# Two-layer trunk: spatial gating mixer, retention mixer, squared-ReLU feed-forwards, final norm

A Trainium2 kernel in Tile, and a series of changes to it. Each change is traced through the code, then its result is given.

The kernel keeps the residual stream transposed in eight `xT` chunks and runs a list of `steps`, most of them multiplying one prepared weight piece. All weights but `a_w_s` are loaded by DMA into `raw` tiles and split into a high part on ScalarE and a low part on VectorE, so that each product with them is built from three matmuls in PSUM, mostly by `mm3`. Most evacuations are generators: `launch` starts them, `advance()` moves each pending one a stage further in later steps, and `refill()` prepares weight pieces ahead of use. The statistics of the norms ahead of the mixers and feed-forwards are summed in `state["ssq"]`, and a VectorE Newton iteration turns them into `r4` and `rbc`, which scale matmul outputs afterwards. Tracked dependencies and the slot counts of the tags order the engines, with ten `big` slots shared by all large intermediates.

## The inputs

The reference program's inputs, by name, type and shape:

~~~text
x: float32 [1, 512, 1024]
norm_mix_g: float32 [2, 1024]
norm_ffn_g: float32 [2, 1024]
a_w_in: float32 [1, 1024, 4096]
a_b_in: float32 [1, 4096]
a_v_norm_g: float32 [1, 2048]
a_w_s: float32 [1, 8, 128, 128]
a_b_s: float32 [1, 8, 128]
a_w_out: float32 [1, 2048, 1024]
b_w_in: float32 [1, 1024, 6144]
b_head_norm_g: float32 [1, 2048]
b_w_out: float32 [1, 2048, 1024]
mlp_w1: float32 [2, 1024, 4096]
mlp_w2: float32 [2, 4096, 1024]
final_norm_g: float32 [1024]
~~~

## The kernel

This version passes the check below.

~~~python
from contextlib import ExitStack
import numpy as np
import concourse.bass as bass
import concourse.tile as tile
from concourse import bass_utils, mybir
from concourse.masks import make_identity
from concourse._compat import with_exitstack
F32 = mybir.dt.float32
F32R = mybir.dt.float32r
I32 = mybir.dt.int32
AF = mybir.ActivationFunctionType
ALU = mybir.AluOpType
PSUM = bass.MemoryType.PSUM
P = 128
T = 512
D = 1024
KD = D // P
NT = T // P
FF = 4096
GW = 2048
H = 4
DK = 256
DV = 512
EPS = 1e-6
GELU_C = 0.7978845608028654
GELU_K = 0.044715
class Raw:
    def __init__(self, src, parts=1):
        self.src, self.parts, self.tile, self.done = src, parts, None, 0
class Piece:
    def __init__(self, raw, view, shape):
        self.raw, self.view, self.shape = raw, view, shape
        self.hi = self.lo = None
def pieces_f(w, rows, cols):
    out = []
    for c in range(cols[0], cols[1], 256):
        raw = Raw(w[rows[0] : rows[1], c : c + 256].rearrange("(k p) n -> p k n", p=P))
        for i in range(2):
            out.append(Piece(raw, (slice(None), slice(None), slice(i * P, (i + 1) * P)), [P, 8, P]))
    return out
def pieces_t(w, rows, cols, parts=1):
    out = []
    for r in range(rows[0], rows[1], 512):
        raw = Raw(w[r : r + 512, cols[0] : cols[1]].rearrange("(k p) n -> p k n", p=P), parts)
        for i in range(2):
            out.append(Piece(raw, (slice(None), slice(2 * i, 2 * i + 2), slice(None)), [P, 2, 512]))
    return out
def pieces_o(w, rows, cols):
    out = []
    for c in range(cols[0], cols[1], 512):
        raw = Raw(w[rows[0] : rows[1], c : c + 512].rearrange("(k p) n -> p k n", p=P))
        for i in range(2):
            out.append(Piece(raw, (slice(None), slice(None), slice(i * 256, (i + 1) * 256)), [P, 4, 256]))
    return out
@with_exitstack
def trunk(ctx, tc, x, norm_mix_g, norm_ffn_g, a_w_in, a_b_in, a_v_norm_g, a_w_s, a_b_s, a_w_out,
          b_w_in, b_head_norm_g, b_w_out, mlp_w1, mlp_w2, final_norm_g, trig, decay, out):
    nc = tc.nc
    ctx.enter_context(tc.manual_schedule())
    keep = ctx.enter_context(tc.tile_pool(name="keep", bufs=1))
    wts = ctx.enter_context(tc.tile_pool(name="wts", bufs=3))
    bigp = ctx.enter_context(tc.tile_pool(name="bigp", bufs=10))
    work = ctx.enter_context(tc.tile_pool(name="work", bufs=2))
    psum = ctx.enter_context(tc.tile_pool(name="psum", bufs=6, space=PSUM))
    RAW_BUFS, LOOK = 2, 3
    def big(shape, dt, name):
        return bigp.tile(shape, dt, tag="big", name=name)
    def tmp(name, tag, bufs=2):
        return work.tile([P, T], F32, tag=tag, name=name, bufs=bufs)
    def zt(name):
        return tmp(name, "z", 4)
    def z2t(name):
        return tmp(name, "z2", 4)
    def acc(name):
        return psum.tile([P, 512], F32, tag="acc", name=name, bufs=6)
    def mis(name):
        return psum.tile([P, 512], F32, tag="mis", name=name, bufs=2)
    def f32(ap):
        return ap.bitcast(F32)
    xT = [keep.tile([P, T], F32, name=f"xT{k}") for k in range(KD)]
    hH = [keep.tile([P, T], F32R, name=f"hH{k}") for k in range(KD)]
    hL = [keep.tile([P, T], F32R, name=f"hL{k}") for k in range(KD)]
    ident = keep.tile([P, P], F32, name="ident")
    onesr = keep.tile([P, P], F32R, name="onesr")
    rows = keep.tile([P, P], F32, name="rows")
    gT = keep.tile([P, 80], F32, name="gT")
    wide = keep.tile([P, D], F32, name="wide")
    rbc, r2bc = wide[:, 0:T], wide[:, T:D]
    r4 = keep.tile([P, NT], F32, name="r4")
    rh4 = keep.tile([P, NT], F32, name="rh4")
    vgh = keep.tile([P, 16], F32, name="vgh")
    make_identity(nc, ident)
    nc.gpsimd.memset(rows, 1.0)
    vecs = [
        norm_mix_g.rearrange("l (k p) -> (l k) p", p=P),
        norm_ffn_g.rearrange("l (k p) -> (l k) p", p=P),
        a_v_norm_g.rearrange("l (k p) -> (l k) p", p=P),
        b_head_norm_g.rearrange("l (k p) -> (l k) p", p=P),
        a_b_in[0:1, 0:GW].rearrange("l (k p) -> (l k) p", p=P),
    ]
    rows2 = keep.tile([16, P], F32, name="rows2")
    nc.scalar.dma_start(out=rows2, in_=vecs[0])
    nc.scalar.copy(out=onesr, in_=rows)
    MIX, FFN, VG, HG, BU = 0, 16, 32, 48, 64
    order, steps, raws, pending = [], [], [], []
    pos = {"raw": 0, "piece": 0, "low": 0, "done": 0}
    def load_part(r):
        if r.tile is None:
            r.tile = wts.tile([P] + list(r.src.shape[1:]), F32, tag="raw", name=f"raw{raws.index(r)}", bufs=RAW_BUFS)
        s = r.src.shape[1] // r.parts
        i = r.done
        nc.sync.dma_start(out=r.tile[:, i * s : (i + 1) * s, :], in_=r.src[:, i * s : (i + 1) * s, :])
        r.done += 1
    def load_raws(upto):
        while pos["raw"] < min(upto, len(raws)):
            r = raws[pos["raw"]]
            while r.done < r.parts:
                load_part(r)
            pos["raw"] += 1
    def prep_tiles(i):
        p = order[i]
        p.hi = wts.tile(p.shape, F32R, tag="wH", name=f"wH{i}", bufs=4)
        p.lo = wts.tile(p.shape, F32R, tag="wL", name=f"wL{i}", bufs=3)
    def prep(upto, low=None):
        low = upto if low is None else low
        while pos["piece"] < min(upto, len(order)):
            p = order[pos["piece"]]
            load_raws(raws.index(p.raw) + RAW_BUFS)
            prep_tiles(pos["piece"])
            nc.scalar.copy(out=p.hi, in_=p.raw.tile[p.view])
            pos["piece"] += 1
        while pos["low"] < min(low, len(order)):
            p = order[pos["low"]]
            nc.vector.tensor_sub(out=p.lo, in0=p.raw.tile[p.view], in1=f32(p.hi))
            pos["low"] += 1
    def launch(g):
        if next(g, "end") != "end":
            pending.append(g)
    def advance():
        for g in list(pending):
            if next(g, "end") == "end":
                pending.remove(g)
    def flush():
        while pending:
            advance()
    def refill():
        n = pos["done"]
        prep(n + (LOOK if n >= 4 else 1), n + (LOOK - 1 if n >= 4 else 1))
    def step(fn, *ps):
        for p in ps:
            order.append(p)
            if p.raw not in raws:
                raws.append(p.raw)
        steps.append((fn, ps))
    def do(fn):
        step(lambda: fn())
    def mm3(ps, ah, al, bh, bl, start, stop):
        nc.tensor.matmul(ps, lhsT=ah, rhs=bh, start=start, stop=False)
        nc.tensor.matmul(ps, lhsT=ah, rhs=bl, start=False, stop=False)
        nc.tensor.matmul(ps, lhsT=al, rhs=bh, start=False, stop=stop)
    state = {}
    def norm_chunk(k, gcol):
        g = gT[:, gcol + k : gcol + k + 1]
        nc.vector.tensor_scalar_mul(hH[k], xT[k], g)
        nc.vector.scalar_tensor_tensor(out=hL[k], in0=xT[k], scalar=g, in1=f32(hH[k]), op0=ALU.mult, op1=ALU.subtract)
        squares(k, gcol)
    def squares(k, gcol):
        if k == 0:
            state["ssq"] = tmp(f"ssq{gcol}", "ssq", 1)
            nc.scalar.activation(state["ssq"], xT[k], AF.Square)
        else:
            sq = tmp(f"sq{gcol}_{k}", "sq")
            nc.scalar.activation(sq, xT[k], AF.Square)
            nc.gpsimd.tensor_tensor(out=state["ssq"], in0=state["ssq"], in1=sq, op=ALU.add)
    def rsqrt(dst, a, n, name):
        y, t = [work.tile([P, n], F32, tag=f"rs{i}_{n}", name=f"{name}_{i}", bufs=2) for i in range(2)]
        nc.vector.tensor_scalar(out=t.bitcast(I32), in0=a.bitcast(I32), scalar1=1, scalar2=None, op0=ALU.logical_shift_right)
        nc.vector.tensor_scalar(out=y.bitcast(I32), in0=t.bitcast(I32), scalar1=-1.0, scalar2=float(0x5F3759DF - (1 << 31)), op0=ALU.mult, op1=ALU.add)
        for i in range(3):
            nc.vector.tensor_mul(t, y, y)
            nc.vector.scalar_tensor_tensor(out=t, in0=t, scalar=0.5, in1=a, op0=ALU.mult, op1=ALU.mult)
            nc.vector.scalar_tensor_tensor(out=dst if i == 2 else y, in0=t, scalar=1.5, in1=y, op0=ALU.subtract, op1=ALU.mult)
    def over_tokens(v):
        return v.unsqueeze(2).broadcast_to([P, NT, P])
    def by_token(v):
        return v.rearrange("p (n j) -> p n j", j=P)
    diag_mask = ident.unsqueeze(1).broadcast_to([P, NT, P])
    def split(src, name, low=nc.vector):
        tag = "uz" if src.shape[1] == T else "small"
        hi, lo = [work.tile(list(src.shape), F32R, tag=tag, name=f"{name}_{i}", bufs=2) for i in range(2)]
        nc.scalar.copy(out=hi, in_=src)
        low.tensor_tensor(out=lo, in0=src, in1=f32(hi), op=ALU.subtract)
        return hi, lo
    def stats(ssq, dst, scale, name):
        hi, lo = split(ssq, f"st_{name}", nc.gpsimd)
        yield
        ps = mis(f"st_{name}")
        nc.tensor.matmul(ps, lhsT=onesr, rhs=hi, start=True, stop=False)
        nc.tensor.matmul(ps, lhsT=onesr, rhs=lo, start=False, stop=True)
        own = tmp(f"own_{name}", "uz")
        a = work.tile([P, NT], F32, tag="ms", name=f"ms_{name}", bufs=2)
        nc.vector.tensor_tensor(out=by_token(own), in0=by_token(ps), in1=diag_mask, op=ALU.mult)
        nc.vector.tensor_reduce(out=a, in_=by_token(own), op=ALU.add, axis=mybir.AxisListType.X)
        nc.vector.tensor_scalar(out=a, in0=a, scalar1=scale, scalar2=EPS, op0=ALU.mult, op1=ALU.add)
        rsqrt(dst, a, NT, f"rs_{name}")
        yield
    def spread(src, dst, name):
        d = []
        for part in split(src, f"sp_{name}"):
            dg = work.tile([P, T], F32R, tag="uz", name=f"dg{len(d)}_{name}", bufs=2)
            nc.vector.tensor_tensor(out=by_token(dg), in0=diag_mask, in1=over_tokens(f32(part)), op=ALU.mult)
            d.append(dg)
        yield
        ps = mis(f"bc_{name}")
        nc.tensor.matmul(ps, lhsT=onesr, rhs=d[0], start=True, stop=False)
        nc.tensor.matmul(ps, lhsT=onesr, rhs=d[1], start=False, stop=True)
        nc.scalar.copy(out=dst, in_=ps)
    def norm(name, wide=True, square=False):
        yield from stats(state["ssq"], r4, 1.0 / D, name)
        if wide:
            yield from spread(r4, rbc, name)
            if square:
                nc.scalar.activation(r2bc, rbc, AF.Square)
    def mm_f(p, ps, bH, bL, ks, last):
        for k in ks:
            mm3(ps, p.hi[:, k, :], p.lo[:, k, :], bH[k], bL[k], k == 0, k == last)
    def mm_o(p, t, ps, bH, bL):
        ts = slice(t * P, (t + 1) * P)
        for k in range(4):
            mm3(ps, p.hi[:, k, ts], p.lo[:, k, ts], bH[:, k, :], bL[:, k, :], k == 0, k == 3)
    def feat(p, bufs, evac, name, behind=None):
        def run(p):
            ps = acc(name)
            mm_f(p, ps, *bufs(), range(8), 7)
            advance()
            refill()
            if behind:
                behind()
            launch(evac(ps))
        step(run, p)
    def feat_late(p, q, evacs, name):
        def run(p, q):
            pa, pb = acc(f"{name}a"), acc(f"{name}b")
            flush()
            for r, ps in ((p, pa), (q, pb)):
                mm_f(r, ps, hH, hL, range(7), 7)
            for r, ps in ((p, pa), (q, pb)):
                mm_f(r, ps, hH, hL, [7], 7)
            advance()
            refill()
            launch(evacs[0](pa))
            launch(evacs[1](pb))
        step(run, p, q)
    def tokens(plist, bufs, evac, name, behind=None, last=None):
        accs = {}
        behind = behind or {}
        def one(i):
            def run(p):
                if i == 0:
                    for n in range(NT):
                        accs[n] = acc(f"{name}_{n}")
                aH, aL = bufs()
                for n in range(NT):
                    s = slice(n * P, (n + 1) * P)
                    for k in range(2):
                        kk = 2 * i + k
                        mm3(accs[n], aH[kk][:, s], aL[kk][:, s], p.hi[:, k, :], p.lo[:, k, :], kk == 0, kk == 7)
                advance()
                refill()
                if i in behind:
                    behind[i]()
                if i == 3:
                    for n in range(NT):
                        launch(evac(n, accs[n]))
            return run
        for i, p in enumerate(plist[:2] if last else plist):
            step(one(i), p)
        if last:
            step(lambda *ps: last(bufs, accs, evac, *ps), *plist[2:])
    def hs():
        return hH, hL
    win = a_w_in[0]
    v_raw, gu, yH, yL, bx = {}, {}, {}, {}, {}
    ssqv = keep.tile([P, NT, 4], F32, name="ssqv")
    rs4 = keep.tile([P, NT], F32, name="rs4")
    xr2 = [big([P, 2, NT, 256], F32, f"xr{b}") for b in range(2)]
    xb = x.rearrange("o (n p) d -> p (o n) d", p=P)
    def load_x(b, h=None):
        s = slice(0, 256) if h is None else slice(h * P, (h + 1) * P)
        nc.sync.dma_start(out=xr2[b // 2][:, b % 2, :, s], in_=xb[:, :, b * 256 + s.start : b * 256 + s.stop])
    def load_a():
        bx["v"] = big([P, GW], F32, "bvb")
        nc.sync.dma_start(out=bx["v"], in_=a_b_in[0, GW : 2 * GW].partition_broadcast(P))
        bx["ws"] = big([P, 2, 8, P], F32, "ws")
        nc.sync.dma_start(out=bx["ws"][:, 0], in_=a_w_s[0].rearrange("g t s -> t g s"))
    def columns(src, lo, hi):
        n = hi - lo
        ps = mis(f"g_t{lo}")
        nc.tensor.transpose(ps[:, 0:n], src[0:n, :], ident[0:n, 0:n])
        nc.vector.tensor_copy(gT[:, lo:hi], ps[:, 0:n])
    def x_chunk(k, first=None):
        ps = mis(f"xt{k}")
        for n in range(NT):
            nc.tensor.transpose(ps[:, n * P : (n + 1) * P], xr2[k // 4][:, k // 2 % 2, n, (k % 2) * P : (k % 2 + 1) * P], ident)
        if first:
            g = gT[:, MIX + k : MIX + k + 1]
            first[0]()
            nc.vector.tensor_scalar_mul(hH[k], ps, g)
            first[1]()
            nc.vector.scalar_tensor_tensor(out=hL[k], in0=ps, scalar=g, in1=f32(hH[k]), op0=ALU.mult, op1=ALU.subtract)
            nc.scalar.copy(out=xT[k], in_=ps)
            squares(k, MIX)
        else:
            nc.scalar.copy(out=xT[k], in_=ps)
            norm_chunk(k, MIX)
    def ws_prep():
        w = bx["ws"]
        for i in range(2):
            ps = mis(f"wst{i}")
            for g in range(4):
                nc.tensor.transpose(ps[:, g * P : (g + 1) * P], w[:, 0, 4 * i + g, :], ident)
            nc.scalar.copy(out=w[:, 1, 4 * i : 4 * i + 4, :], in_=ps.rearrange("p (g t) -> p g t", t=P))
        nc.gpsimd.affine_select(out=w[:, 1], in_=w[:, 1], pattern=[[0, 8], [1, P]], compare_op=ALU.is_ge, fill=0.0, base=0, channel_multiplier=-1)
        bsh = bx["bs"] = w[:, 0]
        nc.sync.dma_start(out=bsh, in_=a_b_s[0].partition_broadcast(P))
        nc.gpsimd.tensor_scalar(out=bsh, in0=bsh, scalar1=0.5, scalar2=None, op0=ALU.mult)
        nc.gpsimd.tensor_scalar(out=vgh, in0=gT[:, VG : VG + 16], scalar1=0.5, scalar2=None, op0=ALU.mult)
    def gelu2(dst, z, z2):
        nc.vector.scalar_tensor_tensor(out=z2, in0=z2, scalar=1.0 / GELU_K, in1=z, op0=ALU.add, op1=ALU.mult)
        nc.scalar.activation(z2, z2, AF.Tanh, scale=GELU_C * GELU_K)
        yield
        nc.vector.scalar_tensor_tensor(out=dst, in0=z2, scalar=1.0, in1=z, op0=ALU.add, op1=ALU.mult)
    def evac_v(j):
        def ev(n, ps):
            if n == 0:
                v_raw[j] = big([P, NT, 512], F32, f"v{j}")
            z, z2 = zt(f"vz{j}_{n}"), z2t(f"vs{j}_{n}")
            nc.vector.scalar_tensor_tensor(out=z, in0=ps, scalar=r4[:, n : n + 1], in1=bx["v"][:, j * 512 : (j + 1) * 512], op0=ALU.mult, op1=ALU.add)
            nc.scalar.activation(z2, z, AF.Square)
            yield
            yield from gelu2(v_raw[j][:, n, :], z, z2)
            nc.scalar.activation(z2, v_raw[j][:, n, :], AF.Square, accum_out=ssqv[:, n, j : j + 1])
        return ev
    def v_stats():
        s = work.tile([P, NT], F32, tag="ms", name="ssv", bufs=2)
        a = work.tile([P, NT], F32, tag="ms2", name="msv", bufs=1)
        nc.vector.tensor_reduce(out=s, in_=ssqv, op=ALU.add, axis=mybir.AxisListType.X)
        nc.vector.tensor_scalar(out=a, in0=s, scalar1=0.25 / GW, scalar2=EPS, op0=ALU.mult, op1=ALU.add)
        rsqrt(rs4, a, NT, "rs_v")
        nc.vector.tensor_scalar_mul(rs4, rs4, 0.5)
        v_scale(0)
    def v_scale(j):
        for n in range(NT):
            v = v_raw[j][:, n, :]
            nc.scalar.activation(v, v, AF.Copy, scale=rs4[:, n : n + 1])
    def evac_u(f):
        def ev(ps):
            j, c = f // 4, f % 4
            if c == 0:
                gu[j] = big([P, 4, T], F32, f"gu{j}")
            z, z2 = zt(f"uz{f}"), z2t(f"us{f}")
            nc.vector.tensor_mul(z, ps, rbc)
            nc.scalar.activation(z, z, AF.Identity, bias=gT[:, BU + f : BU + f + 1])
            nc.scalar.activation(z2, z, AF.Square)
            yield
            yield from gelu2(gu[j][:, c, :], z, z2)
        return ev
    def gate(f):
        j, c, g = f // 4, f % 4, f // 2
        ps = mis(f"sg{f}")
        for n in range(NT):
            nc.tensor.matmul(ps[:, n * P : (n + 1) * P], lhsT=v_raw[j][:, n, c * P : (c + 1) * P], rhs=bx["ws"][:, 1, g, :], start=True, stop=True)
        def gen():
            if c == 0:
                yH[j] = big([P, 4, T], F32R, f"yH{j}")
                yL[j] = big([P, 4, T], F32R, f"yL{j}")
            s = zt(f"sg{f}")
            nc.vector.scalar_tensor_tensor(
                out=s.rearrange("p (n t) -> p n t", t=P),
                in0=ps.rearrange("p (n t) -> p n t", t=P),
                scalar=vgh[:, f : f + 1],
                in1=bx["bs"][:, g : g + 1, :].broadcast_to([P, NT, P]),
                op0=ALU.mult,
                op1=ALU.add,
            )
            nc.gpsimd.tensor_tensor(out=s, in0=s, in1=gu[j][:, c, :], op=ALU.mult)
            yield
            nc.scalar.copy(out=yH[j][:, c, :], in_=s)
            yield
            nc.vector.tensor_sub(out=yL[j][:, c, :], in0=s, in1=f32(yH[j][:, c, :]))
        launch(gen())
    def evac_x(gcol=None, scaled=False):
        def ev(i, ps):
            if scaled:
                t = tmp(f"xs{i}", "uz")
                nc.vector.tensor_mul(t, ps, r2bc)
                nc.vector.tensor_add(xT[i], xT[i], t)
            else:
                nc.vector.tensor_add(xT[i], xT[i], ps)
            if gcol is not None:
                norm_chunk(i, gcol)
        return ev
    def out_piece(p, i, h, name, gcol=None, before=None, behind=None):
        ev = evac_x(gcol)
        def run(p):
            if before:
                before()
            for t in range(2):
                ps = acc(f"{name}{h}_{i}{t}")
                mm_o(p, t, ps, yH[h], yL[h])
                if t == 1:
                    advance()
                    refill()
                    if behind:
                        behind()
                ev(2 * i + t, ps)
        step(run, p)
    def nxt(g, times=1):
        return lambda: [next(g, None) for _ in range(times)]
    nrm = norm("mix0")
    vl = [pieces_t(win, (0, D), (GW + 512 * j, GW + 512 * (j + 1)), parts=4 if j == 0 else 1) for j in range(4)]
    accs0 = {}
    def v0(i):
        def run(p):
            if i == 0:
                for n in range(NT):
                    accs0[n] = acc(f"v0_{n}")
            if i in (1, 2):
                x_chunk(2 * i + 2)
                x_chunk(2 * i + 3)
                prep(i + 2)
            for k in range(2):
                kk = 2 * i + k
                if i == 0 and k == 1:
                    x_chunk(2)
                    x_chunk(3)
                    prep(2)
                if i == 3:
                    prep(5 + k)
                    next(nrm)
                wh, wl = p.hi[:, k, :], p.lo[:, k, :]
                for j, (h, w) in enumerate(((hH, wh), (hH, wl), (hL, wh))):
                    for n in range(NT):
                        nc.tensor.matmul(accs0[n], lhsT=h[kk][:, n * P : (n + 1) * P], rhs=w, start=kk == 0 and j == 0, stop=kk == 7 and j == 2)
                if i == 2 and k == 0:
                    columns(rows, 16, 80)
            if i == 3:
                for n in range(NT):
                    launch(evac_v(0)(n, accs0[n]))
                next(nrm)
        return run
    for i, p in enumerate(vl[0]):
        step(v0(i), p)
    tokens(vl[1], hs, evac_v(1), "v1", {1: nxt(nrm)})
    tokens(vl[2], hs, evac_v(2), "v2", {1: ws_prep})
    tokens(vl[3], hs, evac_v(3), "v3")
    ul = [pieces_f(win, (0, D), (512 * j, 512 * (j + 1))) for j in range(4)]
    ol = [pieces_o(a_w_out[0], (512 * j, 512 * (j + 1)), (0, D)) for j in range(4)]
    def U(j, i, f=None):
        feat(ul[j][i], hs, evac_u(4 * j + i), f"u{j}_{i}", (lambda: gate(f)) if f is not None else None)
    def O(j, i, f=None):
        out_piece(ol[j][i], i, j, "o", FFN if j == 3 else None, behind=(lambda: gate(f)) if f is not None else None)
    do(advance)
    U(0, 0)
    do(v_stats)
    U(0, 1)
    U(0, 2)
    U(0, 3)
    for i in range(4):
        U(1, i, i)
        if i == 1:
            do(lambda: v_scale(1))
    U(2, 0, 4)
    U(2, 1)
    do(lambda: v_scale(2))
    for i in range(4):
        O(0, i)
    U(2, 2, 5)
    U(2, 3, 6)
    U(3, 0, 7)
    U(3, 1)
    do(advance)
    for i in range(4):
        O(1, i, 8 + i)
        if i == 2:
            do(lambda: v_scale(3))
    U(3, 2)
    U(3, 3, 12)
    for i in range(4):
        O(2, i, 13 + i if i < 3 else None)
    do(flush)
    for i in range(4):
        O(3, i)
    aH, aL = {}, {}
    def evac_a(q, i):
        def ev(ps):
            b = 2 * q + i // 4
            if i % 4 == 0:
                aH[b] = big([P, 4, T], F32R, f"aH{q}_{i}")
                aL[b] = big([P, 4, T], F32R, f"aL{q}_{i}")
            h, l = aH[b][:, i % 4, :], aL[b][:, i % 4, :]
            r, s = zt(f"r{i}"), z2t(f"rr{i}")
            nc.scalar.activation(r, ps, AF.Relu)
            nc.scalar.activation(s, r, AF.Square)
            nc.vector.tensor_mul(h, r, r)
            yield
            nc.vector.tensor_sub(out=l, in0=s, in1=f32(h))
        return ev
    def acts(q):
        def get():
            return tuple([d[j][:, c, :] for j in (2 * q, 2 * q + 1) for c in range(4)] for d in (aH, aL))
        return get
    def up(l, q, behind=None, late=False):
        pl = pieces_f(mlp_w1[l], (0, D), (1024 * q, 1024 * (q + 1)))
        behind = behind or {}
        i = 0
        if late:
            feat_late(pl[0], pl[1], (evac_a(q, 0), evac_a(q, 1)), f"up{l}{q}")
            i = 2
        while i < 8:
            feat(pl[i], hs, evac_a(q, i), f"up{l}{q}_{i}", behind.get(i))
            i += 1
    def down(l, q, gcol=None):
        pl = pieces_f(mlp_w2[l], (1024 * q, 1024 * (q + 1)), (0, D))
        ev = evac_x(gcol, True)
        do(flush)
        for i in range(8):
            def evac(ps, i=i):
                ev(i, ps)
                return iter(())
            feat(pl[i], acts(q), evac, f"dn{l}{q}_{i}")
    nrm_f0 = norm("ffn0", square=True)
    up(0, 0, {2: nxt(nrm_f0), 3: nxt(nrm_f0, 2), 5: nxt(nrm_f0)}, late=True)
    up(0, 1)
    down(0, 0)
    up(0, 2)
    down(0, 1)
    up(0, 3)
    down(0, 2)
    down(0, 3, gcol=MIX + 8)
    bw = b_w_in[0]
    QW, KW, VW, GWT = 0, H * DK, 2 * H * DK, 2 * H * DK + H * DV
    nrm1 = norm("mix1")
    tab, qk, vv, pp, oo, gt = {}, {}, {}, {}, {}, {}
    POFF = [0, 512, 896, 1152]
    def load_b():
        tab["t"] = big([P, 4, T], F32, "trg")
        nc.sync.dma_start(out=tab["t"][:, 0:2, :], in_=trig)
        tab["d"] = big([P, H, T], F32, "dec")
        nc.sync.dma_start(out=tab["d"], in_=decay)
    def trig_scaled():
        for i in range(2):
            nc.vector.tensor_mul(tab["t"][:, 2 + i, :], tab["t"][:, i, :], rbc)
    def rope(h, which, pa, pb):
        cos, sin = tab["t"][:, 2, :], tab["t"][:, 3, :]
        if which == 0:
            qk[h] = (big([P, 4, T], F32R, f"qkH{h}"), big([P, 4, T], F32R, f"qkL{h}"))
        m = [zt(f"m{h}{which}{i}") for i in range(4)]
        nc.vector.tensor_mul(m[0], pa, cos)
        nc.vector.tensor_mul(m[3], pa, sin)
        nc.vector.tensor_mul(m[1], pb, sin)
        nc.vector.tensor_mul(m[2], pb, cos)
        nc.gpsimd.tensor_tensor(out=m[0], in0=m[0], in1=m[1], op=ALU.subtract)
        nc.gpsimd.tensor_tensor(out=m[2], in0=m[2], in1=m[3], op=ALU.add)
        yield
        for i, mm in ((0, m[0]), (1, m[2])):
            hi, lo = qk[h][0][:, 2 * which + i, :], qk[h][1][:, 2 * which + i, :]
            nc.scalar.copy(out=hi, in_=mm)
            nc.vector.tensor_sub(out=lo, in0=mm, in1=f32(hi))
    def qk_unit(h, behind=None):
        behind = behind or {}
        for which in range(2):
            c0 = (QW, KW)[which] + h * DK
            pl = pieces_f(bw, (0, D), (c0, c0 + DK))
            got = []
            def evac(ps, which=which, got=got):
                got.append(ps)
                return rope(h, which, *got) if len(got) == 2 else iter(())
            for i in range(2):
                feat(pl[i], hs, evac, f"qk{h}{which}{i}", behind.get(2 * which + i))
    def evac_vv(h):
        def ev(n, ps):
            if n == 0:
                vv[h] = (big([P, NT, DV], F32R, f"vvH{h}"), big([P, NT, DV], F32R, f"vvL{h}"))
            hi, lo = vv[h][0][:, n, :], vv[h][1][:, n, :]
            nc.scalar.activation(hi, ps, AF.Copy, scale=r4[:, n : n + 1])
            nc.vector.scalar_tensor_tensor(out=lo, in0=ps, scalar=r4[:, n : n + 1], in1=f32(hi), op0=ALU.mult, op1=ALU.subtract)
            return iter(())
        return ev
    def scores(h, j):
        if j == 0:
            pp[h] = (big([P, 1280], F32R, f"pH{h}"), big([P, 1280], F32R, f"pL{h}"))
        qh, ql = qk[h]
        n = T - j * P
        ps = mis(f"sc{h}{j}")
        js, iss = slice(j * P, (j + 1) * P), slice(j * P, T)
        for d in range(2):
            mm3(ps[:, :n], qh[:, 2 + d, js], ql[:, 2 + d, js], qh[:, d, iss], ql[:, d, iss], d == 0, d == 1)
        def gen():
            pm = tmp(f"pm{h}{j}", "sq")
            hi, lo = pp[h][0][:, POFF[j] : POFF[j] + n], pp[h][1][:, POFF[j] : POFF[j] + n]
            nc.vector.tensor_mul(pm[:, :n], ps[:, :n], tab["d"][:, h, :n])
            nc.scalar.copy(out=hi, in_=pm[:, :n])
            yield
            nc.vector.tensor_sub(out=lo, in0=pm[:, :n], in1=f32(hi))
        launch(gen())
    def av(h, c):
        if c == 0:
            oo[h] = big([P, 4, T], F32, f"o{h}")
        vhi, vlo = vv[h]
        ph, pl = pp[h]
        ps = mis(f"av{h}{c}")
        cs = slice(c * P, (c + 1) * P)
        for j in range(NT):
            s = slice(POFF[j], POFF[j] + T - j * P)
            mm3(ps[:, j * P :], vhi[:, j, cs], vlo[:, j, cs], ph[:, s], pl[:, s], j == 0, j == NT - 1)
        def gen():
            o = oo[h][:, c, :]
            if c == 0:
                state["ssqh"] = tmp(f"ssqh{h}", "ssq", 1)
                nc.scalar.activation(state["ssqh"], ps, AF.Square)
            else:
                sq = tmp(f"sqh{h}{c}", "sq")
                nc.scalar.activation(sq, ps, AF.Square)
                nc.gpsimd.tensor_tensor(out=state["ssqh"], in0=state["ssqh"], in1=sq, op=ALU.add)
            nc.scalar.activation(o, ps, AF.Copy, scale=gT[:, HG + 4 * h + c : HG + 4 * h + c + 1])
            yield
            yield
            nc.vector.tensor_mul(o, o, gt[h][:, c, :])
        launch(gen())
    def head_norm(h):
        yield from stats(state["ssqh"], rh4, 1.0 / DV, f"h{h}")
        yield from spread(rh4, r2bc, f"h{h}")
    def make_y(h, cs):
        if 0 in cs:
            yH[h] = big([P, 4, T], F32R, f"ryH{h}")
            yL[h] = big([P, 4, T], F32R, f"ryL{h}")
        def gen():
            for c in cs:
                nc.vector.tensor_mul(oo[h][:, c, :], oo[h][:, c, :], r2bc)
                nc.scalar.copy(out=yH[h][:, c, :], in_=oo[h][:, c, :])
            for c in cs:
                nc.vector.tensor_sub(out=yL[h][:, c, :], in0=oo[h][:, c, :], in1=f32(yH[h][:, c, :]))
            return
            yield
        launch(gen())
    def evac_g(h, c):
        def ev(ps):
            if c == 0:
                gt[h] = big([P, 4, T], F32, f"gt{h}")
            z, s = zt(f"gz{h}{c}"), z2t(f"gs{h}{c}")
            nc.vector.tensor_mul(z, ps, rbc)
            nc.scalar.activation(s, z, AF.Sigmoid)
            yield
            nc.vector.tensor_mul(gt[h][:, c, :], z, s)
        return ev
    def v_unit(h, behind=None):
        tokens(pieces_t(bw, (0, D), (VW + h * DV, VW + (h + 1) * DV)), hs, evac_vv(h), f"vv{h}", behind)
    def g_unit(h, behind):
        pl = pieces_f(bw, (0, D), (GWT + h * DV, GWT + (h + 1) * DV))
        for i in range(4):
            feat(pl[i], hs, evac_g(h, i), f"g{h}_{i}", behind.get(i))
    def o_unit(h, gcol=None, behind=None):
        behind = behind or {}
        pl = pieces_o(b_w_out[0], (h * DV, (h + 1) * DV), (0, D))
        for i in range(4):
            out_piece(pl[i], i, h, "ro", gcol, behind=behind.get(i))
    def each(fn, h):
        return {i: (lambda i=i: fn(h, i)) for i in range(4)}
    def finish_head(h):
        g = head_norm(h)
        return {0: nxt(g, 3), 1: nxt(g), 2: lambda: make_y(h, (0, 1)), 3: lambda: make_y(h, (2, 3))}
    v_unit(0, {0: nxt(nrm1), 1: nxt(nrm1, 2), 3: nxt(nrm1)})
    do(trig_scaled)
    qk_unit(0)
    g_unit(0, each(scores, 0))
    qk_unit(1, each(av, 0))
    hn0, sc1 = head_norm(0), each(scores, 1)
    fin = {0: nxt(hn0), 1: nxt(hn0, 2), 2: lambda: (next(hn0, None), make_y(0, (0, 1))), 3: lambda: make_y(0, (2, 3))}
    v_unit(1, {i: (lambda i=i: (sc1[i](), fin[i]())) for i in range(4)})
    g_unit(1, each(av, 1))
    o_unit(0, behind=finish_head(1))
    for h in (2, 3):
        qk_unit(h)
        v_unit(h, each(scores, h))
        g_unit(h, each(av, h))
        o_unit(h - 1, behind=finish_head(h))
    o_unit(H - 1, gcol=FFN + 8)
    xtok = [None, None]
    r2 = keep.tile([P, NT], F32, name="r2")
    ssf = keep.tile([P, NT, 2], F32, name="ssf")
    ms0 = keep.tile([P, NT], F32, name="ms0")
    def to_tokens(c, n):
        if n == 0:
            xtok[c] = big([P, NT, 512], F32, f"xtok{c}")
        ps = mis(f"tt{c}{n}")
        for k in range(4):
            nc.tensor.transpose(ps[:, k * P : (k + 1) * P], xT[4 * c + k][:, n * P : (n + 1) * P], ident)
        nc.scalar.copy(out=xtok[c][:, n, :], in_=ps)
    nrm_f1 = norm("ffn1", wide=False)
    def s2():
        next(nrm_f1, None)
        nc.vector.tensor_mul(r2, r4, r4)
    def evac_last(q, c):
        def ev(n, ps):
            xv = xtok[c][:, n, :]
            nc.vector.scalar_tensor_tensor(out=xv, in0=ps, scalar=r2[:, n : n + 1], in1=xv, op0=ALU.mult, op1=ALU.add)
            if q == 3:
                nc.scalar.activation(tmp(f"fsq{c}{n}", "sq"), xv, AF.Square, accum_out=ssf[:, n, c : c + 1])
                if c == 0:
                    nc.vector.tensor_scalar(out=ms0[:, n : n + 1], in0=ssf[:, n, 0:1], scalar1=1.0 / D, scalar2=EPS, op0=ALU.mult, op1=ALU.add)
                nc.gpsimd.tensor_tensor(out=xv, in0=xv, in1=wide[:, 512 * c : 512 * (c + 1)], op=ALU.mult)
            return iter(())
        return ev
    def finish(n):
        a = [work.tile([P, 1], F32, tag=f"fa{i}", name=f"fa{i}_{n}", bufs=2) for i in range(3)]
        t, y = [work.tile([P, 1], F32, tag=f"fy{i}", name=f"fy{i}_{n}", bufs=2) for i in range(2)]
        nc.vector.scalar_tensor_tensor(out=a[0], in0=ssf[:, n, 1:2], scalar=1.0 / D, in1=ms0[:, n : n + 1], op0=ALU.mult, op1=ALU.add)
        yield
        nc.vector.tensor_scalar(out=t.bitcast(I32), in0=a[0].bitcast(I32), scalar1=1, scalar2=None, op0=ALU.logical_shift_right)
        nc.vector.tensor_scalar_mul(a[1], a[0], 0.25)
        nc.vector.tensor_scalar_mul(a[2], a[0], 0.0625)
        yield
        nc.vector.tensor_scalar(out=y.bitcast(I32), in0=t.bitcast(I32), scalar1=-1.0, scalar2=float(0x5F3759DF - (1 << 31)), op0=ALU.mult, op1=ALU.add)
        yield
        for i in range(3):
            nc.vector.scalar_tensor_tensor(out=t, in0=y, scalar=a[i], in1=y, op0=ALU.mult, op1=ALU.mult)
            yield
            nc.vector.scalar_tensor_tensor(out=y, in0=t, scalar=3.0, in1=y, op0=ALU.subtract, op1=ALU.mult)
            yield
        o = [zt(f"out0{n}"), z2t(f"out1{n}")]
        nc.scalar.activation(o[0], xtok[0][:, n, :], AF.Copy, scale=y)
        nc.sync.dma_start(out=out[0, n * P : (n + 1) * P, 0:512], in_=o[0])
        nc.vector.tensor_scalar_mul(o[1], xtok[1][:, n, :], y)
        nc.sync.dma_start(out=out[0, n * P : (n + 1) * P, 512:1024], in_=o[1])
    def ends(bufs, accs, evac, *ps):
        aH, aL = bufs()
        fins = []
        def go(steps):
            for _ in range(steps):
                for g in list(fins):
                    if next(g, "end") == "end":
                        fins.remove(g)
        for n in range(NT):
            s = slice(n * P, (n + 1) * P)
            for i, p in enumerate(ps):
                for k in range(2):
                    kk = 4 + 2 * i + k
                    mm3(accs[n], aH[kk][:, s], aL[kk][:, s], p.hi[:, k, :], p.lo[:, k, :], False, kk == 7)
            launch(evac(n, accs[n]))
            go(5)
            fins.append(finish(n))
            go(4 if n < 2 else 0)
        go(16)
    def down_t(q):
        do(flush)
        for c in range(2):
            tokens(pieces_t(mlp_w2[1], (1024 * q, 1024 * (q + 1)), (512 * c, 512 * (c + 1))), acts(q), evac_last(q, c), f"dt{q}{c}",
                   last=ends if q == 3 and c == 1 else None)
    tt = {2: [(0, 0), (0, 1)], 3: [(0, 2)], 4: [(0, 3)], 5: [(1, 0)], 6: [(1, 1)], 7: [(1, 2), (1, 3)]}
    up(1, 0, {i: (lambda v=v, i=i: ([to_tokens(*a) for a in v], next(nrm_f1) if i == 2 else s2() if i == 3 else None)) for i, v in tt.items()}, late=True)
    def load_gain():
        nc.sync.dma_start(out=wide, in_=final_norm_g.partition_broadcast(P))
        nc.vector.tensor_scalar_mul(wide, wide, 0.125)
    do(load_gain)
    up(1, 1)
    down_t(0)
    up(1, 2)
    down_t(1)
    up(1, 3)
    down_t(2)
    down_t(3)
    for h in range(2):
        load_x(0, h)
        load_part(raws[0])
    load_x(1)
    load_part(raws[0])
    load_part(raws[0])
    load_x(2)
    load_raws(2)
    load_x(3)
    for i in range(1, 5):
        nc.sync.dma_start(out=rows[(i - 1) * 16 : i * 16, :], in_=vecs[i])
    load_a()
    columns(rows2, 0, 16)
    prep_tiles(0)
    for k in range(2):
        p = order[0]
        x_chunk(k, [lambda: nc.scalar.copy(out=p.hi[:, k, :], in_=p.raw.tile[:, k, :]),
                    lambda: nc.vector.tensor_sub(out=p.lo[:, k, :], in0=p.raw.tile[:, k, :], in1=f32(p.hi[:, k, :]))])
    pos["piece"] = pos["low"] = 1
    loaded_b = False
    for fn, ps in steps:
        pos["done"] += len(ps)
        fn(*ps)
        refill()
        if pos["done"] >= 100 and not loaded_b:
            load_b()
            loaded_b = True
    flush()
_INS = ["x", "norm_mix_g", "norm_ffn_g", "a_w_in", "a_b_in", "a_v_norm_g", "a_w_s", "a_b_s", "a_w_out",
        "b_w_in", "b_head_norm_g", "b_w_out", "mlp_w1", "mlp_w2", "final_norm_g"]
_OUTS = [((1, T, D), "float32")]
def _tables():
    f = np.float32
    lin = np.arange(DK // 2, dtype=f) * f(1.0 / (DK // 2 - 1))
    lin[-1] = 1.0
    inv = f(1.0) / np.power(10000.0, lin.astype(np.float64)).astype(f)
    ang = (np.arange(T, dtype=f)[:, None] * inv[None, :]).astype(np.float64)
    trig = np.stack([np.cos(ang).T, np.sin(ang).T], axis=1).astype(f)
    lg = np.log((f(1.0) - f(2.0) ** (f(-5.0) - np.arange(H, dtype=f))).astype(f)).astype(np.float64)
    diff = np.arange(T)[None, :] - np.arange(P)[:, None]
    dec = np.where(diff[None] >= 0, np.exp(lg[:, None, None] * np.maximum(diff, 0)[None]), 0.0)
    dec = (dec * DK**-0.5).astype(f).transpose(1, 0, 2)
    return np.ascontiguousarray(trig), np.ascontiguousarray(dec)
def kernel(**inputs):
    import concourse.bacc as _bacc
    import concourse.tile as _tile
    from concourse.bass_utils import run_bass_kernel_spmd as _run
    nc = _bacc.Bacc("TRN2", target_bir_lowering=False, num_devices=1)
    arrays, args = {}, []
    trig, dec = _tables()
    given = [(n, inputs[n]) for n in _INS] + [("trig", trig), ("decay", dec)]
    for name, a in given:
        a = np.ascontiguousarray(a)
        arrays[f"in_{name}_dram"] = a
        args.append(nc.dram_tensor(f"in_{name}_dram", a.shape, mybir.dt.from_np(a.dtype), kind="ExternalInput").ap())
    for i, (shape, dtype) in enumerate(_OUTS):
        dt = mybir.dt.from_np(np.dtype(dtype))
        args.append(nc.dram_tensor(f"out_{i}_dram", shape, dt, kind="ExternalOutput").ap())
    with _tile.TileContext(nc) as tc:
        trunk(tc, *args)
    r = _run(nc, [arrays], core_ids=[0])
    got = tuple(r.results[0][f"out_{i}_dram"] for i in range(len(_OUTS)))
    return got[0]
~~~

## The check

Each version is built for the chip and then run in the instruction-level simulator with its race detector on. The run must end, and the outputs must be finite and agree with the reference within bounds. A version can fail by a data race (a PSUM bank conflict among them), a semaphore race, a deadlock, NaN or inf, wrong values, a read of memory that it has not written, or a refusal by the build. The simulator fills memory that was never written with NaN and refuses most reads of bytes that still belong to an earlier tile. Tile gives a tile its slot at its first write; tiles of one tag take their slots in the order in which the code first writes them, while other ready work may be reordered; a deadlock over slots is found when the kernel is built.

## Change 1, to the kernel above

~~~diff
--- before.py
+++ after.py
@@ -160,10 +160,12 @@
         nc.tensor.matmul(ps, lhsT=al, rhs=bh, start=False, stop=stop)
     state = {}
     def norm_chunk(k, gcol):
+        norm_split(k, gcol)
+        squares(k, gcol)
+    def norm_split(k, gcol):
         g = gT[:, gcol + k : gcol + k + 1]
         nc.vector.tensor_scalar_mul(hH[k], xT[k], g)
         nc.vector.scalar_tensor_tensor(out=hL[k], in0=xT[k], scalar=g, in1=f32(hH[k]), op0=ALU.mult, op1=ALU.subtract)
-        squares(k, gcol)
     def squares(k, gcol):
         if k == 0:
             state["ssq"] = tmp(f"ssq{gcol}", "ssq", 1)
@@ -299,7 +301,7 @@
         nc.tensor.transpose(ps[:, 0:n], src[0:n, :], ident[0:n, 0:n])
         nc.vector.tensor_copy(gT[:, lo:hi], ps[:, 0:n])
     def x_chunk(k, first=None):
-        ps = mis(f"xt{k}")
+        ps = (mis, acc)[k // 2 % 2](f"xt{k}")
         for n in range(NT):
             nc.tensor.transpose(ps[:, n * P : (n + 1) * P], xr2[k // 4][:, k // 2 % 2, n, (k % 2) * P : (k % 2 + 1) * P], ident)
         if first:
@@ -309,10 +311,9 @@
             first[1]()
             nc.vector.scalar_tensor_tensor(out=hL[k], in0=ps, scalar=g, in1=f32(hH[k]), op0=ALU.mult, op1=ALU.subtract)
             nc.scalar.copy(out=xT[k], in_=ps)
-            squares(k, MIX)
         else:
             nc.scalar.copy(out=xT[k], in_=ps)
-            norm_chunk(k, MIX)
+            norm_split(k, MIX)
     def ws_prep():
         w = bx["ws"]
         for i in range(2):
@@ -420,23 +421,28 @@
     nrm = norm("mix0")
     vl = [pieces_t(win, (0, D), (GW + 512 * j, GW + 512 * (j + 1)), parts=4 if j == 0 else 1) for j in range(4)]
     accs0 = {}
+    def two_chunks(i):
+        prep(i + 2)
+        for k in (2 * i + 2, 2 * i + 3):
+            x_chunk(k)
+        for k in (2 * i, 2 * i + 1):
+            squares(k, MIX)
     def v0(i):
         def run(p):
             if i == 0:
                 for n in range(NT):
                     accs0[n] = acc(f"v0_{n}")
             if i in (1, 2):
-                x_chunk(2 * i + 2)
-                x_chunk(2 * i + 3)
-                prep(i + 2)
+                two_chunks(i)
             for k in range(2):
                 kk = 2 * i + k
                 if i == 0 and k == 1:
-                    x_chunk(2)
-                    x_chunk(3)
-                    prep(2)
+                    two_chunks(0)
                 if i == 3:
                     prep(5 + k)
+                    if k == 0:
+                        squares(6, MIX)
+                        squares(7, MIX)
                     next(nrm)
                 wh, wl = p.hi[:, k, :], p.lo[:, k, :]
                 for j, (h, w) in enumerate(((hH, wh), (hH, wl), (hL, wh))):
@@ -782,6 +788,9 @@
     for i in range(1, 5):
         nc.sync.dma_start(out=rows[(i - 1) * 16 : i * 16, :], in_=vecs[i])
     load_a()
+    warm = mis("warm")
+    for _ in range(5):
+        nc.tensor.matmul(warm[:, 0:P], lhsT=ident, rhs=ident, start=True, stop=True)
     columns(rows2, 0, 16)
     prep_tiles(0)
     for k in range(2):
~~~

The change moves the `squares` calls out of `x_chunk` into the `v0` steps, alternates `x_chunk` between `mis` and `acc` tiles, runs `prep` before the chunks, and adds five `warm` matmuls. Two things are to be checked: whether `xt6` and `xt7` can get `acc` slots while the four `accs0` tiles are open, and whether `state["ssq"]` holds each chunk's square exactly once before `nrm` reads it.

`acc` has six slots. Step 0 of `v0` creates the four `accs0` tiles and first writes them in its `kk == 0` matmuls. `(mis, acc)[k // 2 % 2]` sends chunks 2, 3, 6 and 7 to `acc`. `xt2` and `xt3` come at `i == 0 and k == 1`, so 4 + 2 = 6 slots are taken. Each is read only by `nc.scalar.copy(out=xT[k], in_=ps)`, because `norm_split` reads `xT[k]`. Those copies stand two steps ahead of `xt6` and `xt7`, whose waits therefore end on work already written. `warm` has no reader and returns its `mis` slot after its fifth matmul.

`two_chunks(0)` squares chunks 0 and 1, `two_chunks(1)` chunks 2 and 3, `two_chunks(2)` chunks 4 and 5. Step 3 squares 6 and 7 at `k == 0`, ahead of its first `next(nrm)`. Neither `x_chunk` nor `norm_split` calls `squares`, so each chunk enters once. `norm` looks up `state["ssq"]` only at that first `next`, and `split` depends on the GpSimd addition for chunk 7. The sum it reads holds all eight squares.

Verdict: it passes the check.

Result: the version passed the check.

## Change 2, to the kernel above

~~~diff
--- before.py
+++ after.py
@@ -185,14 +185,14 @@
     def by_token(v):
         return v.rearrange("p (n j) -> p n j", j=P)
     diag_mask = ident.unsqueeze(1).broadcast_to([P, NT, P])
-    def split(src, name, low=nc.vector):
+    def split(src, name):
         tag = "uz" if src.shape[1] == T else "small"
         hi, lo = [work.tile(list(src.shape), F32R, tag=tag, name=f"{name}_{i}", bufs=2) for i in range(2)]
         nc.scalar.copy(out=hi, in_=src)
-        low.tensor_tensor(out=lo, in0=src, in1=f32(hi), op=ALU.subtract)
+        nc.vector.tensor_sub(out=lo, in0=src, in1=f32(hi))
         return hi, lo
     def stats(ssq, dst, scale, name):
-        hi, lo = split(ssq, f"st_{name}", nc.gpsimd)
+        hi, lo = split(ssq, f"st_{name}")
         yield
         ps = mis(f"st_{name}")
         nc.tensor.matmul(ps, lhsT=onesr, rhs=hi, start=True, stop=False)
@@ -451,7 +451,7 @@
         return run
     for i, p in enumerate(vl[0]):
         step(v0(i), p)
-    tokens(vl[1], hs, evac_v(1), "v1", {1: nxt(nrm)})
+    tokens(vl[1], hs, evac_v(1), "v1", {0: nxt(nrm)})
     tokens(vl[2], hs, evac_v(2), "v2", {1: ws_prep})
     tokens(vl[3], hs, evac_v(3), "v3")
     ul = [pieces_f(win, (0, D), (512 * j, 512 * (j + 1))) for j in range(4)]
@@ -626,7 +626,7 @@
             nc.scalar.activation(o, ps, AF.Copy, scale=gT[:, HG + 4 * h + c : HG + 4 * h + c + 1])
             yield
             yield
-            nc.vector.tensor_mul(o, o, gt[h][:, c, :])
+            nc.gpsimd.tensor_tensor(out=o, in0=o, in1=gt[h][:, c, :], op=ALU.mult)
         launch(gen())
     def head_norm(h):
         yield from stats(state["ssqh"], rh4, 1.0 / DV, f"h{h}")
@@ -652,7 +652,7 @@
             nc.vector.tensor_mul(z, ps, rbc)
             nc.scalar.activation(s, z, AF.Sigmoid)
             yield
-            nc.vector.tensor_mul(gt[h][:, c, :], z, s)
+            nc.gpsimd.tensor_tensor(out=gt[h][:, c, :], in0=z, in1=s, op=ALU.mult)
         return ev
     def v_unit(h, behind=None):
         tokens(pieces_t(bw, (0, D), (VW + h * DV, VW + (h + 1) * DV)), hs, evac_vv(h), f"vv{h}", behind)
@@ -676,9 +676,10 @@
     g_unit(0, each(scores, 0))
     qk_unit(1, each(av, 0))
     hn0, sc1 = head_norm(0), each(scores, 1)
-    fin = {0: nxt(hn0), 1: nxt(hn0, 2), 2: lambda: (next(hn0, None), make_y(0, (0, 1))), 3: lambda: make_y(0, (2, 3))}
+    fin = {0: nxt(hn0), 1: nxt(hn0, 2), 2: nxt(hn0), 3: lambda: make_y(0, (0, 1))}
     v_unit(1, {i: (lambda i=i: (sc1[i](), fin[i]())) for i in range(4)})
-    g_unit(1, each(av, 1))
+    av1 = each(av, 1)
+    g_unit(1, {0: av1[0], 1: av1[1], 2: lambda: (av1[2](), make_y(0, (2, 3))), 3: av1[3]})
     o_unit(0, behind=finish_head(1))
     for h in (2, 3):
         qk_unit(h)
@@ -728,7 +729,7 @@
             yield
             nc.vector.scalar_tensor_tensor(out=y, in0=t, scalar=3.0, in1=y, op0=ALU.subtract, op1=ALU.mult)
             yield
-        o = [zt(f"out0{n}"), z2t(f"out1{n}")]
+        o = [zt(f"out{c}{n}") for c in range(2)]
         nc.scalar.activation(o[0], xtok[0][:, n, :], AF.Copy, scale=y)
         nc.sync.dma_start(out=out[0, n * P : (n + 1) * P, 0:512], in_=o[0])
         nc.vector.tensor_scalar_mul(o[1], xtok[1][:, n, :], y)
@@ -748,9 +749,9 @@
                     kk = 4 + 2 * i + k
                     mm3(accs[n], aH[kk][:, s], aL[kk][:, s], p.hi[:, k, :], p.lo[:, k, :], False, kk == 7)
             launch(evac(n, accs[n]))
-            go(5)
+            go(6)
             fins.append(finish(n))
-            go(4 if n < 2 else 0)
+            go(4)
         go(16)
     def down_t(q):
         do(flush)
~~~

The change moves `split`'s subtraction to Vector and two gate multiplies to GpSimd, shifts `nrm` and head-0 `make_y` calls, and alters output tiles and `go` counts in the tail. Two things are to be checked: whether `gt[1]` can get one of the ten `big` slots relative to the last read of `oo[0]`, and whether every `finish(n)` runs to its end with `z` slots available.

`gt[1]` is first written in the `advance()` of step 1 of `g_unit(1)`. By then the ten `big` slots hold both `tab` tiles, `oo[0]`, `oo[1]`, and two tiles each of `pp[1]`, `vv[1]` and head 0's `yH`/`yL`. `oo[0]` is last read by `make_y(0, (2, 3))` in step 2, which is later code.

The waiting write is `nc.gpsimd.tensor_tensor(out=gt[h][:, c, :], in0=z, in1=s, op=ALU.mult)`, so GpSimd stops. `make_y` uses Vector and ScalarE. Nothing they run before it needs GpSimd: head 1's gates take two of four `z` slots, `sqh11` and `sqh12` take the two `sq` slots, and the `oo` multiply is on GpSimd as well. `oo[0]` is released and GpSimd continues.

`finish` has nine yields and ends on its tenth `next`. It gets 4 from `go(4)` and 6 from the next block's `go(6)`; the last gets 4 + 16. `launch(evac(n, accs[n]))` writes `ssf` first. Four `z` slots serve two tiles per block, and a reuse among them waits only on work of two blocks earlier.

Verdict: it passes the check.

Result: the version passed the check.

## Change 3, on top of change 2

~~~diff
--- before.py
+++ after.py
@@ -676,10 +676,9 @@
     g_unit(0, each(scores, 0))
     qk_unit(1, each(av, 0))
     hn0, sc1 = head_norm(0), each(scores, 1)
-    fin = {0: nxt(hn0), 1: nxt(hn0, 2), 2: nxt(hn0), 3: lambda: make_y(0, (0, 1))}
+    fin = {0: nxt(hn0), 1: nxt(hn0, 2), 2: lambda: (next(hn0, None), make_y(0, (0, 1))), 3: lambda: make_y(0, (2, 3))}
     v_unit(1, {i: (lambda i=i: (sc1[i](), fin[i]())) for i in range(4)})
-    av1 = each(av, 1)
-    g_unit(1, {0: av1[0], 1: av1[1], 2: lambda: (av1[2](), make_y(0, (2, 3))), 3: av1[3]})
+    g_unit(1, each(av, 1))
     o_unit(0, behind=finish_head(1))
     for h in (2, 3):
         qk_unit(h)
~~~

The change returns both head-0 `make_y` calls to steps 2 and 3 of `v_unit(1)` and leaves `g_unit(1)` with only its `av` calls. Two things are to be checked: whether `hn0` has finished writing `r2bc` before `make_y(0, (0, 1))` reads it, and whether the ten `big` slots cover `yH[0]`, `yL[0]`, `vv[1]`, `oo[1]` and `gt[1]` in first-write order.

`head_norm(0)` yields three times: after `split`, after `rsqrt`, and after the two `dg` tiles. Its fourth `next` runs the `bc_` matmuls and `nc.scalar.copy(out=dst, in_=ps)` with `dst` being `r2bc`. `fin` makes one call in step 0, two in step 1 and one in step 2, and the step 2 lambda makes that fourth call ahead of `make_y(0, (0, 1))`. The multiplies by `r2bc` therefore depend on a copy already written.

At step 2 of `v_unit(1)` the live `big` tiles are two `tab`, `oo[0]`, two `qk[1]` and two `pp[1]`, so `yH[0]` and `yL[0]` make nine. In step 3 `sc1[3]` is the last reader of `qk[1]` and `make_y(0, (2, 3))` the last of `oo[0]`. Both stand ahead of the writes of `vv[1]`, so the live set becomes two `tab`, two `pp[1]`, two `y` and two `vv[1]`, which is eight. `oo[1]` is the ninth in `g_unit(1)`, and `gt[1]` the tenth. No request waits on a reader that comes later in the code.

Verdict: it passes the check.

Result: the version passed the check.

## Change 4, on top of change 3

~~~diff
--- before.py
+++ after.py
@@ -451,7 +451,7 @@
         return run
     for i, p in enumerate(vl[0]):
         step(v0(i), p)
-    tokens(vl[1], hs, evac_v(1), "v1", {0: nxt(nrm)})
+    tokens(vl[1], hs, evac_v(1), "v1", {1: nxt(nrm)})
     tokens(vl[2], hs, evac_v(2), "v2", {1: ws_prep})
     tokens(vl[3], hs, evac_v(3), "v3")
     ul = [pieces_f(win, (0, D), (512 * j, 512 * (j + 1))) for j in range(4)]
@@ -626,7 +626,7 @@
             nc.scalar.activation(o, ps, AF.Copy, scale=gT[:, HG + 4 * h + c : HG + 4 * h + c + 1])
             yield
             yield
-            nc.gpsimd.tensor_tensor(out=o, in0=o, in1=gt[h][:, c, :], op=ALU.mult)
+            nc.vector.tensor_mul(o, o, gt[h][:, c, :])
         launch(gen())
     def head_norm(h):
         yield from stats(state["ssqh"], rh4, 1.0 / DV, f"h{h}")
@@ -652,7 +652,7 @@
             nc.vector.tensor_mul(z, ps, rbc)
             nc.scalar.activation(s, z, AF.Sigmoid)
             yield
-            nc.gpsimd.tensor_tensor(out=gt[h][:, c, :], in0=z, in1=s, op=ALU.mult)
+            nc.vector.tensor_mul(gt[h][:, c, :], z, s)
         return ev
     def v_unit(h, behind=None):
         tokens(pieces_t(bw, (0, D), (VW + h * DV, VW + (h + 1) * DV)), hs, evac_vv(h), f"vv{h}", behind)
~~~

The change moves the last `nrm` step from piece 0 to piece 1 of `vl[1]` and returns the `gt` and `oo` gate multiplies from GpSimd to Vector. Two things are to be checked: whether `rbc` is written before `evac_u` first reads it, and whether each `gt[h][:, c, :]` is written before the multiply in `av` reads it.

`norm("mix0")` needs four `next` calls, the fourth of which copies the spread factors into `rbc`. Step 3 of `v0` makes three. The fourth now sits at `{1: nxt(nrm)}` in the steps of `vl[1]`. The first reader of `rbc` is `nc.vector.tensor_mul(z, ps, rbc)` in `evac_u`, launched by `U(0, 0)`, which follows all steps of `vl[2]` and `vl[3]`. The write stands ahead of the read.

In `g_unit(1)` step c launches the `av` generator and then `evac_g(1, c)`. The next `advance()` moves `av` to its second `yield` and writes `gt[h][:, c, :]`; the one after runs `nc.vector.tensor_mul(o, o, gt[h][:, c, :])`. For head 0 the `av` calls come a whole unit later, in `qk_unit(1)`. Each slice is written before it is read.

The move to Vector also meets no slot wait on later work. `make_y(0, (2, 3))`, the last reader of `oo[0]`, belongs to `v_unit(1)`. Two `tab`, two `pp[1]`, two `vv[1]`, two `y` and `oo[1]` make nine, and `gt[1]` is the tenth.

Verdict: it passes the check.

Result: the version passed the check.

## Change 5, to the kernel above

~~~diff
--- before.py
+++ after.py
@@ -160,6 +160,9 @@
         nc.tensor.matmul(ps, lhsT=al, rhs=bh, start=False, stop=stop)
     state = {}
     def norm_chunk(k, gcol):
+        norm_split(k, gcol)
+        squares(k, gcol)
+    def norm_split(k, gcol):
         g = gT[:, gcol + k : gcol + k + 1]
         nc.vector.tensor_scalar_mul(hH[k], xT[k], g)
         nc.vector.scalar_tensor_tensor(out=hL[k], in0=xT[k], scalar=g, in1=f32(hH[k]), op0=ALU.mult, op1=ALU.subtract)
~~~

The change makes `norm_chunk` call a new `norm_split` and then `squares`, with the former body, including its closing `squares` call, becoming `norm_split`. Two things are to be checked: whether each chunk's square enters `state["ssq"]` exactly once per norm, and whether the one-slot `ssq` tag can serve every tile that `squares` creates at `k == 0`.

`norm_split` keeps the whole former body, so its last line is still `squares(k, gcol)`. `norm_chunk` calls `norm_split(k, gcol)` and then `squares(k, gcol)` itself. In the first norm, chunks 0 and 1 go through the `first` branch of `x_chunk`, which calls `squares(k, MIX)` once. Chunks 2 to 7 go through `norm_chunk` and are added twice. `state["ssq"]` thus collects 2 + 12 = 14 chunk squares where eight are meant.

The later norms reach `norm_chunk` for all eight chunks from `evac_x`. At `k == 0` the second call makes a fresh tile that replaces the first, and chunks 1 to 7 count twice, which gives 15. The one-slot tag still serves this: the replaced tile has one writing activation and no reader, so its slot comes back.

`stats` multiplies the inflated sum by `1.0 / D`, so `r4` and `rbc` come out too small by roughly the root of 14/8. `evac_v` multiplies by `r4` ahead of the Tanh, which no later norm can undo. The output is finite and wrong.

Verdict: it gives wrong values.

Result: the version gave wrong values.

~~~text
output 0 (1, 512, 1024): relative error 3.620e-01 (under 2e-2 is asked for); farthest at (0, 40, 133): 8.167547225952148 for -44.6794548034668
~~~

## Change 6, to the kernel above

~~~diff
--- before.py
+++ after.py
@@ -189,10 +189,10 @@
         tag = "uz" if src.shape[1] == T else "small"
         hi, lo = [work.tile(list(src.shape), F32R, tag=tag, name=f"{name}_{i}", bufs=2) for i in range(2)]
         nc.scalar.copy(out=hi, in_=src)
-        low.tensor_tensor(out=lo, in0=src, in1=f32(hi), op=ALU.subtract)
+        nc.vector.tensor_sub(out=lo, in0=src, in1=f32(hi))
         return hi, lo
     def stats(ssq, dst, scale, name):
-        hi, lo = split(ssq, f"st_{name}", nc.gpsimd)
+        hi, lo = split(ssq, f"st_{name}")
         yield
         ps = mis(f"st_{name}")
         nc.tensor.matmul(ps, lhsT=onesr, rhs=hi, start=True, stop=False)
~~~

The change computes `lo` in `split` on Vector for every caller, where `stats` previously passed `nc.gpsimd`. Two things are to be checked: whether the Vector subtraction is ordered after the last GpSimd addition into `ssq` and the ScalarE copy into `hi`, and whether the two `uz` slots can pass through `hi`, `lo`, `own` and the `dg` tiles in first-write order.

`squares` writes `state["ssq"]` on ScalarE at `k == 0` and adds chunks 1 to 7 in place on GpSimd. `split` then issues `nc.scalar.copy(out=hi, in_=src)` and `nc.vector.tensor_sub(out=lo, in0=src, in1=f32(hi))`. The subtraction reads `src`, last written by the addition for chunk 7, and `hi`, written by the copy. Both are tracked dependencies on other engines and both stand earlier in the code. Neither producer needs anything from the subtraction, so Vector waits and then reads finished values.

The `uz` tag has two slots, first taken by `hi` and `lo`. The two matmuls in `stats` are their only other readers besides the subtraction. `own` comes after those matmuls and takes the slot of `hi`. In `spread` the inner `split` of a 4-column source uses tag `small`, so the next `uz` tiles are the two `dg`. The first takes the slot of `lo`. The second takes that of `own`, last read by `nc.vector.tensor_reduce`, which precedes `rsqrt`. Every request waits only on lines already written.

Verdict: it passes the check.

Result: the version passed the check.

## Change 7, on top of change 1

~~~diff
--- before.py
+++ after.py
@@ -301,7 +301,7 @@
         nc.tensor.transpose(ps[:, 0:n], src[0:n, :], ident[0:n, 0:n])
         nc.vector.tensor_copy(gT[:, lo:hi], ps[:, 0:n])
     def x_chunk(k, first=None):
-        ps = (mis, acc)[k // 2 % 2](f"xt{k}")
+        ps = mis(f"xt{k}")
         for n in range(NT):
             nc.tensor.transpose(ps[:, n * P : (n + 1) * P], xr2[k // 4][:, k // 2 % 2, n, (k % 2) * P : (k % 2 + 1) * P], ident)
         if first:
~~~

The change makes `x_chunk` take its PSUM tile from `mis` for every chunk instead of alternating between `mis` and `acc`. Two things are to be checked: whether the two `mis` slots can pass through `warm`, the `g_t` tiles and all `xt` tiles in first-write order, and whether each `xT[k]` is written before its deferred `squares` call reads it.

`mis` has two slots, so each new tile waits for the one two places earlier. The first-write order is `warm`, `g_t0`, `xt0` to `xt7`, then `g_t16`, since `columns(rows, 16, 80)` follows the `k == 0` matmuls of step 2. `warm` has no reader and leaves after its fifth matmul. `g_t0` is read by one `nc.vector.tensor_copy`. `xt0` and `xt1` are read by the two Vector lines of the `first` branch and by the copy into `xT[k]`; the later `xt` tiles only by that copy. All these readers are written inside the call that fills the tile, ahead of the next request, so no wait points forward. `acc` now holds only the four `accs0` in this phase.

The copies into `xT[0]` and `xT[1]` are in the setup loop, and `two_chunks(0)` squares those chunks. `two_chunks(0)` copies chunks 2 and 3, squared in `two_chunks(1)`. That one copies 4 and 5, squared in `two_chunks(2)`, which copies 6 and 7 for step 3. Each Square depends on a copy issued earlier, and all eight enter once before `next(nrm)`.

Verdict: it passes the check.

Result: the version passed the check.

## Change 8, on top of change 6

~~~diff
--- before.py
+++ after.py
@@ -728,7 +728,7 @@
             yield
             nc.vector.scalar_tensor_tensor(out=y, in0=t, scalar=3.0, in1=y, op0=ALU.subtract, op1=ALU.mult)
             yield
-        o = [zt(f"out0{n}"), z2t(f"out1{n}")]
+        o = [zt(f"out{c}{n}") for c in range(2)]
         nc.scalar.activation(o[0], xtok[0][:, n, :], AF.Copy, scale=y)
         nc.sync.dma_start(out=out[0, n * P : (n + 1) * P, 0:512], in_=o[0])
         nc.vector.tensor_scalar_mul(o[1], xtok[1][:, n, :], y)
@@ -748,9 +748,9 @@
                     kk = 4 + 2 * i + k
                     mm3(accs[n], aH[kk][:, s], aL[kk][:, s], p.hi[:, k, :], p.lo[:, k, :], False, kk == 7)
             launch(evac(n, accs[n]))
-            go(5)
+            go(6)
             fins.append(finish(n))
-            go(4 if n < 2 else 0)
+            go(4)
         go(16)
     def down_t(q):
         do(flush)
~~~

The change takes both output tiles in `finish` from the `z` tag and raises the number of steps that `go` runs around each token block in `ends`. Two things are to be checked: whether a `z` slot is reused only after the output DMA reading it has completed, and whether every `finish(n)` generator reaches its final stores after its `ssf` inputs are written.

Each `finish(n)` takes two `z` tiles, so four blocks take eight tiles through four slots. `out00`, `out10`, `out01` and `out11` fill the slots, and `out02` asks for that of `out00`. Its accessors are the ScalarE activation and the store `nc.sync.dma_start(out=out[0, n * P : (n + 1) * P, 0:512], in_=o[0])`. The slot is released only after both, and the Trainium skill's page "DMA: Bandwidth & Descriptors" states that the full increment of 16 means that the data has landed. That store was written in block 0's `finish`, so the wait does not point forward.

`finish` holds three yields and then two in each of three trips: nine, so the tenth `next` issues the stores. A generator is appended, gets 4 from `go(4)`, and gets 6 from the next block's `go(6)`. The last gets 4 and then up to 16 from `go(16)`. All four end. `launch(evac(n, accs[n]))` writes `ssf[:, n, c : c + 1]` before `fins.append(finish(n))`, and `ms0` was filled in the `c == 0` pass.

Verdict: it passes the check.

Result: the version passed the check.

## Change 9, on top of change 2

~~~diff
--- before.py
+++ after.py
@@ -652,7 +652,7 @@
             nc.vector.tensor_mul(z, ps, rbc)
             nc.scalar.activation(s, z, AF.Sigmoid)
             yield
-            nc.gpsimd.tensor_tensor(out=gt[h][:, c, :], in0=z, in1=s, op=ALU.mult)
+            nc.vector.tensor_mul(gt[h][:, c, :], z, s)
         return ev
     def v_unit(h, behind=None):
         tokens(pieces_t(bw, (0, D), (VW + h * DV, VW + (h + 1) * DV)), hs, evac_vv(h), f"vv{h}", behind)
~~~

The change moves the multiply that writes `gt[h][:, c, :]` from GpSimd to Vector, while the `oo` multiply in `av` stays on GpSimd. Two things are to be checked: whether the GpSimd multiply in `av` reads `gt` only after the Vector write, and whether `gt[1]` can get a `big` slot without waiting on Vector work queued behind its own first write.

`av` yields twice before its GpSimd multiply, while `evac_g` yields once before writing `gt[h][:, c, :]`. In `g_unit(1)` the Vector write falls one `advance()` earlier, and the multiply depends on it, so that read is ordered.

`gt[1]` is first written in step 1's `advance()`. The ten `big` slots then hold two `tab` tiles, `oo[0]`, `oo[1]`, and two each of `pp[1]`, `vv[1]` and head 0's `yH`/`yL`. The kernel enters `tc.manual_schedule()`, and the Trainium skill's page "PSUM — Partial Sum Buffer" states that VectorE's queue is strict FIFO.

`oo[0]` leaves only after the Vector lines of `make_y(0, (2, 3))`, issued in step 2 behind the waiting write. `pp[1]` and `vv[1]` leave after `av(1, 3)`, whose matmuls follow step 3's `mm_f`. That needs a `p.lo` subtracted by Vector in step 1's `refill()`, again behind the write. The `raw` loads stop too, since the next of their two slots to come free waits on that same subtraction. The other holders are needed by later units. Vector waits for a slot that only Vector's own later work can free, so the build deadlocks.

Verdict: it deadlocks.

Result: the version deadlocked.

~~~text
DeadlockException: Deadlock detected!
Tile raw69_5627 (needed by I-5628, InstDMACopy from kernel.py::112) is waiting for a slot of tag 'raw' of pool 'wts' (bufs=2); all of that tag's slots are held by raw67_5402, raw68_5515.
Tile gt1_5596 (needed by I-5626, InstTensorTensor from kernel.py::655) is waiting for a slot of tag 'big' of pool 'bigp' (bufs=10); all of that tag's slots are held by dec_4164, o0_5136, o1_5579, pH1_5360, pL1_5361, ryH0_5531, ryL0_5532, trg_4162, vvH1_5539, vvL1_5540.
If the tiles on a line above must be live at the same time, raise bufs= for their tag or give some of them another tag.
  line 832, in kernel: with _tile.TileContext(nc) as tc:
~~~

## Change 10, on top of change 1

~~~diff
--- before.py
+++ after.py
@@ -433,7 +433,9 @@
                 for n in range(NT):
                     accs0[n] = acc(f"v0_{n}")
             if i in (1, 2):
-                two_chunks(i)
+                x_chunk(2 * i + 2)
+                x_chunk(2 * i + 3)
+                prep(i + 2)
             for k in range(2):
                 kk = 2 * i + k
                 if i == 0 and k == 1:
~~~

The change replaces `two_chunks(i)` in `v0` steps 1 and 2 with two `x_chunk` calls followed by `prep(i + 2)`, while step 0 still calls `two_chunks(0)`. Two things are to be checked: whether the pieces made by `prep(i + 2)` are ready before the matmuls that use them, and whether `state["ssq"]` receives the squares of all eight chunks before `nrm` reads it.

Step 0 still calls `two_chunks(0)`, whose `prep(2)` makes piece 1 for step 1. Step 1 then runs `prep(3)`, which makes piece 2 for step 2, and step 2 runs `prep(4)`, which makes piece 3. Each piece is ready one step before its matmuls. The `x_chunk` calls still fill `xT`, `hH` and `hL` for chunks 4 to 7 through `norm_split`, so the matmul operands are complete.

Neither `x_chunk` nor `norm_split` calls `squares`. In this phase the calls are in `two_chunks` and in step 3. `two_chunks(0)` adds chunks 0 and 1, and step 3 adds 6 and 7 before `next(nrm)`. The calls for 2 and 3 stood in `two_chunks(1)` and those for 4 and 5 in `two_chunks(2)`, neither of which is called any more.

`state["ssq"]` therefore covers 4 × 128 = 512 features, while `stats` scales it by `1.0 / D` with D = 1024. `r4` and `rbc` come out too large, by about the square root of two. `evac_v` and `evac_u` apply them ahead of the Tanh, so the output is finite but wrong.

Verdict: it gives wrong values.

Result: the version gave wrong values.

~~~text
output 0 (1, 512, 1024): relative error 4.440e-01 (under 2e-2 is asked for); farthest at (0, 0, 530): -72.76618194580078 for 12.59333324432373
~~~
